# A change to a kernel

A Trainium2 kernel in raw Bass. Each change is traced through the code before it is run; then its result is given, and at the end why.

## The inputs

From the reference program:

~~~python
D_MODEL = 2048
BATCH = 1
SEQ = 512
DEPTH = 2
DEC_BATCH = 8
DEC_SEQ = 1
PAST_LEN = 2048
PAGE_SIZE = 128
HEAD_DIM = 128
H_A = D_MODEL // (2 * HEAD_DIM)
G_A = 2
R_A = H_A // G_A
CMP_BLOCK = 32
CMP_HID = 256
SEL_BLOCK = 64
N_SEL = 16
WINDOW = 512
H_B = D_MODEL // (2 * HEAD_DIM)
G_B = 2
R_B = H_B // G_B
H_IDX = 16
D_IDX = 128
TOPK_MAX = 256
D_CONV = D_MODEL
CONV_W = 3
N_BUCKETS = 32
REL_MAX_DIST = 1024
Q_BLOCK = 128
RMS_EPS = 1e-6
NEG = -1e30
SEL_FORCE = 1e4
N_ATT = (DEPTH + 1) // 2
N_CONV = DEPTH // 2
ATT_SPLIT = (H_A * HEAD_DIM,) + (G_A * HEAD_DIM,) * 6 + (3 * H_A, H_A * HEAD_DIM, H_B * HEAD_DIM, G_B * HEAD_DIM, G_B * HEAD_DIM, H_IDX * D_IDX, H_IDX, D_IDX, H_B * HEAD_DIM)
P_ATT = sum(ATT_SPLIT)
D_ATT_OUT = (H_A + H_B) * HEAD_DIM
kernel_name = 'hybrid_nsa_dsa_shortconv_decoder_step'
~~~

The reference program's inputs, by name, type and shape:

~~~text
x_prompt: float32 [1, 512, 2048]
x_sample: float32 [8, 1, 2048]
cache_nsa_cmp_k: float32 [1, 160, 128, 2, 128]
cache_nsa_cmp_v: float32 [1, 160, 128, 2, 128]
cache_nsa_slc_k: float32 [1, 160, 128, 2, 128]
cache_nsa_slc_v: float32 [1, 160, 128, 2, 128]
state_nsa_win_k: float32 [1, 8, 512, 2, 128]
state_nsa_win_v: float32 [1, 8, 512, 2, 128]
cache_dsa_k: float32 [1, 160, 128, 2, 128]
cache_dsa_v: float32 [1, 160, 128, 2, 128]
cache_dsa_idx_k: float32 [1, 160, 128, 128]
state_conv: float32 [1, 8, 2, 2048]
page_table: int32 [8, 16]
c_prompt: float32 [1, 2048]
c_sample: float32 [8, 2048]
w_ada: float32 [2, 2048, 6144]
b_ada: float32 [2, 6144]
norm_g: float32 [2, 2048]
rel_bias: float32 [32, 16]
w_in_att: float32 [1, 2048, 8360]
w_out_att: float32 [1, 2048, 2048]
cmp_pe_k: float32 [1, 32, 128]
cmp_w1_k: float32 [1, 4096, 256]
cmp_w2_k: float32 [1, 256, 128]
cmp_pe_v: float32 [1, 32, 128]
cmp_w1_v: float32 [1, 4096, 256]
cmp_w2_v: float32 [1, 256, 128]
w_in_conv: float32 [1, 2048, 8192]
conv_w: float32 [1, 3, 2048]
conv_b: float32 [1, 2048]
w_out_conv: float32 [1, 2048, 2048]
final_norm_g: float32 [2048]
~~~

## The kernel

This version passes the check below. Parts that the changes do not touch are left out, as marked.

~~~python
from contextlib import ExitStack, contextmanager
import concourse.bass as bass
from concourse import mybir
F32 = mybir.dt.float32
F32R = mybir.dt.float32r
I32 = mybir.dt.int32
ALU = mybir.AluOpType
ACT = mybir.ActivationFunctionType
AX = mybir.AxisListType.X
P = 128
D = 2048
KT = D // P
T = 512
TT = T // P
NS = 8
# ... lines 16 to 18 left out
G = 2
NH = 8
NI = 16
PAST = 2048
# ... lines 23 to 25 left out
CB = 32
NCB = PAST // CB
# ... lines 28 to 40 left out
C_ID, C_BD8, C_R16, C_BD16, C_END = 0, 128, 136, 152, 160
C_E8 = C_END + 64
# ... lines 43 to 49 left out
O_S, O_C, O_ALL = 0, 2049, 512 + 2049 + 64
# ... lines 51 to 53 left out
        self.nc, self.ctx, self.i, self.o = nc, ctx, ins, outs
        self.stages, self.stage_sems = 0, []
        self.psum = ctx.enter_context(nc.psum_tensor("psum", [P, 8, 512], F32))
    def sb(self, name, shape, dt=F32, ctx=None):
        return (ctx or self.ctx).enter_context(self.nc.sbuf_tensor(name, shape, dt))
# ... lines 59 to 81 left out
        return self.nc.dram_tensor(name, shape, F32, kind="Internal").ap()
# ... lines 83 to 126 left out
def load_weights(k, eng, n, cols, j=0, turns=1):
# ... lines 128 to 133 left out
        self.k, self.bank = k, bank
# ... lines 135 to 158 left out
    def add_bias(self, dve, at, c, j=0):
# ... lines 160 to 163 left out
    def __init__(self, k, layer, ctx, hp=None, buffers=None):
        self.k, self.layer, self.hp = k, layer, hp
        self.at, self.steps = 48 * layer, 0
# ... lines 167 to 240 left out
    nc, ps = k.nc, k.psum
# ... lines 242 to 371 left out
def stage_project(k):
    nc, ps = k.nc, k.psum
# ... lines 374 to 388 left out
    with ExitStack() as ctx:
        k.wh, k.wl = (k.sb(n, [P, 2, KT * P], F32R, ctx) for n in ("w_high0", "w_low0"))
        out = k.sb("pj_out", [P, 4, TC], ctx=ctx)
        hot = k.sb("pj_hot", [32, T], ctx=ctx)
        heads = k.sb("pj_heads", [2 * NH, BREV], ctx=ctx)
        ada = Ada(k, ctx, 4, "1")
        with nc.Block() as block:
# ... lines 396 to 415 left out
            def _(pe):
# ... lines 417 to 434 left out
                def bias():
# ... lines 436 to 476 left out
            def _(dve):
# ... lines 478 to 490 left out
                def bias():
# ... lines 492 to 513 left out
def stage_rows(k):
    nc, ps = k.nc, k.psum
    tile_in, turned, rows_kept, rows_out, table_in = (k.sem(f"rw_{n}") for n in ("tile_in", "turned", "rows_kept", "rows_out", "table_in"))
    pairs = [(KC, "cmp_k"), (VC, "cmp_v"), (KS, "slc_k"), (VS, "slc_v"), (KW, "win_k"), (VW, "win_v"), (KB, "dsa_k"), (VB, "dsa_v"), (KI, "idx_k")]
    with ExitStack() as ctx:
# ... lines 519 to 521 left out
        with nc.Block() as block:
# ... lines 523 to 551 left out
            def _(dve):
                for n, (tile, name) in enumerate(pairs + [(GW, None)]):
                    width = 256 if name and name != "idx_k" else P
                    dve.wait_ge(turned, n + 1)
                    if name:
                        if n >= 2:
                            dve.wait_ge(rows_out, 32 * (n - 1))
                        to, to_s = rows[:, n % 2, :, 0:width], rows_s[:, n % 2, 0:width]
# ... lines 560 to 635 left out
def stage_index_prompt(k):
    nc, ps = k.nc, k.psum
    q_in, mm_done, relu_done, added, step = [k.sem("ip_q_in0"), k.sem("ip_q_in1")], *(k.sem(f"ip_{n}") for n in ("mm", "relu", "added", "step"))
    k_in = k.sem("ip_k_in")
    with ExitStack() as ctx:
# ... lines 641 to 644 left out
        with nc.Block() as block:
# ... lines 646 to 686 left out
            def _(pool):
                pool.wait_ge(added, NI + 2)
# ... lines 689 to 701 left out
def stage_index_sample(k):
    nc, ps = k.nc, k.psum
# ... lines 704 to 706 left out
    with ExitStack() as ctx:
# ... lines 708 to 712 left out
        with nc.Block() as block:
# ... lines 714 to 721 left out
            def _(pe):
# ... lines 723 to 730 left out
                def turn_keys(j2, s):
                    pe.wait_ge(arrived[s % 2], (j2 + s - s % 2) * (8 * PG) + 16 * PG)
                    for c in range(4):
                        pe.wait_ge(kept, j2 * 4 + (4 * s + c + 1))
                        for g in range(4):
                            mm = pe.transpose(ps[:, 5 + c % 2, g * P:(g + 1) * P], pg[:, s % 2, c * 4 + g, :], k.ident)
                        mm.then_inc(turned, 1)
                def add_logits(j2, s):
                    pe.wait_ge(qcopy, j2 + (s + 1))
                    pe.wait_ge(kept, j2 * 4 + (4 * s + 6))
                    for c in range(4):
                        mm = pe.matmul(ps[:, c, :], qs[:, s % 2, :], kt[:, s % 2, c * 512:(c + 1) * 512], start=False, stop=True, skip_group_check=True)
                    mm.then_inc(used, 1)
# ... lines 744 to 754 left out
                pe.matmul(ps[0:NS, 4, 0:1], k.wsel[:, :], rl[:, PAST:PAST + 1], start=True, stop=True).then_inc(scored, 1)
            @block.scalar
            def _(act):
# ... lines 758 to 765 left out
                nc.scalar.activation(rl[:, PAST:PAST + 1], ps[:, 4, 0:1], ACT.Relu).then_inc(relu_done, 1)
            @block.vector
            def _(dve):
# ... lines 769 to 777 left out
                dve.tensor_copy(sc[:, PAST:PAST + 1], ps[0:NS, 4, 0:1]).then_inc(step, 2)
                dve.wait_ge(step, 2)
def stage_compress(k, which):
    nc, ps = k.nc, k.psum
# ... lines 782 to 788 left out
    with ExitStack() as ctx:
# ... lines 790 to 800 left out
        with nc.Block() as block:
            @block.sync
            def _(sp):
# ... lines 804 to 806 left out
                sp.dma_start(xt[:, 1, 0, 0:G * T].rearrange("p (g c) -> p g c", g=G), k.proj[t:t + 2, :, 0:T].rearrange("g p c -> p g c")).then_inc(prompt_in, 16)
# ... lines 808 to 812 left out
            def _(pe):
# ... lines 814 to 817 left out
                pe.transpose(ps[:, 6, 0:CB], pe_n[:, :], k.ident[0:CB, 0:CB]).then_inc(pe_turned, 1)
# ... lines 819 to 863 left out
                pe.matmul(ps[:, 2, CH:2 * CH], k.const[:, C_FIRST:C_FIRST + 1].broadcast_to([P, P]), x[:, :], start=True, stop=True).then_inc(pe_mm, 1)
                pe.matmul(ps[:, 1, 0:CH], k.const[:, C_BLK:C_BLK + P], e[:, :], start=True, stop=True).then_inc(hid, 1)
# ... lines 866 to 872 left out
            def _(act):
                def copy(o, i):
                    return nc.scalar.activation(o, i, ACT.Copy)
                def keep_rows(j2, s, banks):
                    for c in banks:
                        act.wait_ge(turned, j2 * 8 + (8 * s + c + 9))
                        copy(xt[:, s % 2, :, c * 256:(c + 1) * 256], ps[:, 4 + c % 2, :].rearrange("p (g q) -> p g q", g=G)).then_inc(kept, 1)
                def exp(j2, n):
                    act.wait_ge(x_done, j2 + (n + 1))
                    nc.scalar.activation(e[:, :], x[:, :], ACT.Exp, scale=-1.0).then_inc(exp_done, 1)
# ... lines 883 to 906 left out
            def _(dve):
# ... lines 908 to 920 left out
                def pick(j2, n, scores, rounds, picked):
                    W = len(scores)
# ... lines 923 to 952 left out
                for scores, rounds, picked in picks:
                    dve.wait_ge(picked, len(scores) * (2 * rounds * NS + 1))
                if not keys:
                    dve.tensor_scalar(k.mask_s[:, :], k.mask_s[:, :], TAKEN, NEG, ALU.not_equal, ALU.mult).then_inc(done, 1)
                    dve.memset(k.mask[:, off(0):off(1)], 0.0)
                    dve.tensor_scalar(k.mask[:, off(1):off(TT)], k.mask[:, off(1):off(TT)], TAKEN, NEG, ALU.not_equal, ALU.mult).then_inc(done, 1)
# ... lines 959 to 966 stand in the diff
    vnew_in, turned, kept, used, padded, vused, o_kept, o_turned, added = (
        k.sem("at_" + n) for n in ("vnew", "turned", "kept", "used", "padded", "vused", "o_kept", "o_turned", "added"))
    top, maxed, top_all, shifted, topped, exped, summed, sum_all, rated, prob, diag, pt_mm, placed = (
        {kind: k.sem(f"at_{n}_{kind}") for kind in KINDS}
        for n in ("top", "maxed", "top_all", "shifted", "topped", "exp", "summed", "sum_all", "rated", "prob", "diag", "pt", "placed"))
    cs_mm, cs_step, cs_exp, cs_grouped, cs_out, cs_kept = (k.sem(f"cs_{n}") for n in ("mm", "step", "exp", "grouped", "out", "ct_kept"))
    SLOTS = 8
    arrived = [k.sem(f"at_arrived{b}") for b in range(SLOTS)]
    fills = [(kind, kv, f) for kind, kv in PHASES for f in range(NS * INFO[kind][1] // 8)]
    fill_of = {what: n for n, what in enumerate(fills)}
    shows, seen = [], [0] * SLOTS
    for n, (kind, _, _) in enumerate(fills):
        seen[n % SLOTS] += 16 * (2 if kind == "win" else 8)
# ... lines 980 to 989 stand in the diff
        kt = k.sb("at_kt", [P, 2, G, PAST], ctx=ctx)
# ... lines 991 to 997 stand in the diff
        tops = k.sb("at_tops", [2, 4, 32], ctx=ctx)
        pn = k.sb("at_pn", [32, len(KINDS), 2], ctx=ctx)
        pd = k.sb("at_pd", [32, len(KINDS), 2, NS], ctx=ctx)
        cs_p, cs_pt = p[0:NS * NH, 0, 0:2 * NCB].rearrange("r (a n) -> r a n", a=2), p[:, 1, 0:NS * NH]
        cs_st = k.sb("cs_stat", [NS * NH, 4], ctx=ctx)
        best = k.sb("cs_best", [NS * G, 8], ctx=ctx)
        def width(kind):
# ... lines 1005 to 1011 stand in the diff
        def slot(n):
            b = n % SLOTS
            return (k.w[:, b, :] if b < 4 else more[:, b - 4, :]).rearrange("p (a d) -> p a d", d=256)
        def fill(eng, n):
            if n >= SLOTS:
                kind, kv, f = fills[n - SLOTS]
                if kv == 0:
                    eng.wait_ge(turned, chunk0[kind] + 4 * f + 4)
                else:
                    eng.wait_ge(vused, run0[kind] + (2 * f + 2 if kind == "win" else f + 1))
            kind, kv, f = fills[n]
            name = INFO[kind][2 + kv]
            if kind == "win":
# ... lines 1025 to 1028 left out
        with nc.Block() as block:
            @block.sync
            def _(sp):
                for n in range(0, SLOTS, 2):
                    fill(sp, n)
                for i, kind in enumerate(KINDS):
                    src = k.o[INFO[kind][5]]
                    sp.dma_start(vnew[:, i, :], (src[0, :, WIN - 1] if kind == "win" else src[0, :, 0]).rearrange("s g d -> s (g d)")).then_inc(vnew_in, 16)
                for n in range(SLOTS, len(fills), 2):
# ... lines 1038 to 1069 stand in the diff
                        for c in range(4):
# ... lines 1071 to 1099 stand in the diff
                    for c in range(npg // 2):
                        q = chunk0[kind] + s * (npg // 2) + c
                        n = fill_of[kind, 0, (s * npg + 2 * c) // 8]
                        at = (s * npg + 2 * c) % 8
                        if at == 0:
                            pe.wait_ge(arrived[n % SLOTS], shows[n])
                        if q >= 2:
                            pe.wait_ge(kept, q - 1)
                        for g in range(G):
                            for a in range(2):
                                mm = pe.transpose(ps[:, 3 + q % 2, g * 256 + a * P:g * 256 + (a + 1) * P], slot(n)[:, at + a, g * P:(g + 1) * P], k.ident)
                        mm.then_inc(turned, 1)
                def add_logits(kind, s):
                    qp, W, npg = (k.qpa, k.qpb)[INFO[kind][0]], width(kind), INFO[kind][1]
                    pe.wait_ge(kept, chunk0[kind] + (s + 1) * (npg // 2))
                    for g in range(G):
                        for c in range(4):
                            mm = pe.matmul(logits(kind)[32 * c:32 * c + 32, s // 4, :], qp[:, (s * G + g) * 32:(s * G + g + 1) * 32], kt[:, s % 2, g, c * W:(c + 1) * W], start=False, stop=True, skip_group_check=True)
                    mm.then_inc(used, 1)
                def turn_tops(kind):
                    pe.wait_ge(top[kind], 2)
                    pe.transpose(ps[0:2, MISC[kind], 8:8 + P], st[:, KINDS.index(kind), 0, :], k.ident).then_inc(maxed[kind], 1)
                def spread_tops(kind):
                    pe.wait_ge(top_all[kind], 1)
                    pe.matmul(ps[:, MISC[kind], 140:142], tops[:, :, :].rearrange("a c r -> a (c r)"), k.const[0:2, C_ID:C_ID + 2], start=True, stop=True).then_inc(shifted[kind], 1)
                def add_sums(kind):
                    pe.wait_ge(summed[kind], 1)
                    pe.matmul(ps[:, MISC[kind], 144:146], k.const[:, C_SUM:C_SUM + P], st[:, KINDS.index(kind), 2, :], start=True, stop=True).then_inc(sum_all[kind], 1)
                def turn_probabilities(kind):
                    pe.wait_ge(prob[kind], 2)
                    to = logits(kind)
                    for sh in range(2):
                        for b in range(width(kind) // P):
                            mm = pe.transpose(to[:, sh, b * P:(b + 1) * P], p[:, sh, b * P:(b + 1) * P], k.ident)
                    mm.then_inc(pt_mm[kind], 1)
                    pe.wait_ge(diag[kind], 2)
                    for sh in range(2):
                        mm = pe.transpose(ps[0:NS, MISC[kind], 148 + 32 * sh:180 + 32 * sh], pd[:, KINDS.index(kind), sh, :], k.ident[0:32, 0:32])
# ... lines 1138 to 1148 stand in the diff
                            pe.wait_ge(arrived[n % SLOTS], shows[n])
                        at = 32 * (a % 4)
                        mm = pe.matmul(to[at:at + 32], pages_of(kind)[:, s, a, :], slot(n)[:, (s * npg + a) % 8, :], start=(a < 3), stop=(a >= npg - 4))
# ... lines 1152 to 1163 stand in the diff
                        add_values(kind, s)
                        if s:
                            turn_out(kind, s - 1)
                        if beside and s == 0:
                            turn_tops(beside)
                        if beside and s == 1:
                            spread_tops(beside)
                        if beside and s == 4:
                            add_sums(beside)
                        if beside and s == 5:
# ... lines 1174 to 1218 stand in the diff
                    i, W = KINDS.index(kind), width(kind)
                    if i:
                        act.wait_ge(pt_mm[KINDS[i - 1]], 1)
                    act.wait_ge(topped[kind], 1)
                    for sh in range(2):
# ... lines 1224 to 1259 stand in the diff
                    dve.tensor_copy(cs_p[:, 1, :], cs_p[:, 0, :]).then_inc(cs_step, 1)
                    n = 8
                    for c in (slice(0, 1), slice(31, 33)):
                        dve.tensor_scalar(k.msel[:, c], k.msel[:, c], 1e4, None, ALU.add).then_inc(cs_step, 1)
                        n += 1
                    for r in range(2):
                        dve.wait_ge(cs_step, n)
                        settle(k, dve)
                        dve.max(best[:, :], k.msel[:, :]).then_inc(cs_step, 1)
                        dve.wait_ge(cs_step, n + 1)
                        settle(k, dve)
                        dve.match_replace(k.msel[:, :], best[:, :], k.msel[:, :], TAKEN).then_inc(cs_step, 1)
# ... lines 1272 to 1282 stand in the diff
                        dve.wait_ge(used, u - 1)
                    for c in range(tb):
                        q = chunk0[kind] + s * tb + c
                        dve.wait_ge(turned, q + 1)
                        dve.tensor_copy(kt[:, s % 2, :, c * 256:(c + 1) * 256], ps[:, 3 + q % 2, :].rearrange("p (g q) -> p g q", g=G)).then_inc(kept, 1)
                def own_tops(kind):
                    i = KINDS.index(kind)
                    dve.wait_ge(used, (i + 1) * NS)
                    dve.reduce_max(st[:, i, 0, :], logits(kind), AX).then_inc(top[kind], 1)
                    dve.wait_ge(top[kind], 1)
                    dve.tensor_tensor(st[0:32, i, 0, :], st[0:32, i, 0, :], ps[0:32, MISC[kind], 0:2], ALU.max).then_inc(top[kind], 1)
                def all_tops(kind):
                    dve.wait_ge(maxed[kind], 1)
                    dve.tensor_reduce(tops[:, :, :], ps[0:2, MISC[kind], 8:8 + P].rearrange("p (c r) -> p r c", c=4).unsqueeze(1).broadcast_to([2, 4, 32, 4]), AX, ALU.max).then_inc(top_all[kind], 1)
                def shifts(kind):
                    dve.wait_ge(shifted[kind], 1)
                    dve.tensor_scalar(st[:, KINDS.index(kind), 1, :], ps[:, MISC[kind], 140:142], -1.0, None, ALU.mult).then_inc(topped[kind], 1)
                def sums(kind):
                    i = KINDS.index(kind)
                    dve.wait_ge(exped[kind], 4)
                    dve.tensor_tensor(st[0:32, i, 2, :], st[0:32, i, 2, :], pn[:, i, :], ALU.add).then_inc(summed[kind], 1)
                def probabilities(kind):
                    i, W, gate = KINDS.index(kind), width(kind), INFO[kind][6]
                    rate = st[:, i, 3, :]
                    dve.wait_ge(sum_all[kind], 1)
                    dve.reciprocal(rate, ps[:, MISC[kind], 144:146]).then_inc(rated[kind], 1)
                    dve.wait_ge(rated[kind], 1)
                    if gate is not None:
                        dve.tensor_tensor(rate, rate, k.ga_4[:, :, gate], ALU.mult).then_inc(rated[kind], 1)
                        dve.wait_ge(rated[kind], 2)
                    for sh in range(2):
                        dve.tensor_scalar(p[:, sh, 0:W], p[:, sh, 0:W], st[:, i, 3, sh:sh + 1], None, ALU.mult).then_inc(prob[kind], 1)
                    dve.tensor_tensor(pn[:, i, :], pn[:, i, :], st[0:32, i, 3, :], ALU.mult).then_inc(diag[kind], 1)
                    dve.wait_ge(diag[kind], 1)
                    dve.tensor_tensor(pd[:, i], k.const[0:32, C_OWN:C_OWN + 2 * NS].rearrange("p (a s) -> p a s", a=2), pn[:, i, :].unsqueeze(2).broadcast_to([32, 2, NS]), ALU.mult).then_inc(diag[kind], 1)
                def place(kind):
                    i, npg = KINDS.index(kind), INFO[kind][1]
# ... lines 1320 to 1340 stand in the diff
                        own, to = heads(ps[:, OUT[kind], g * NS * NH:(g + 1) * NS * NH]), heads(k.oS[:, mixer, :])
                        if kind == "dsa":
                            dve.tensor_copy(to, own).then_inc(added, 1)
                        else:
                            dve.tensor_tensor(to, own, to, ALU.add).then_inc(added, 1)
                def keep_outs(kind, beside):
                    for s in range(NS):
                        if beside and s == 0:
                            own_tops(beside)
                        keep_out(kind, s)
                        if beside and s == 0:
                            all_tops(beside)
                        if beside and s == 1:
                            shifts(beside)
                        if beside and s == 3:
# ... lines 1356 to 1388 stand in the diff
    A = mixer == 0
    branches = [(KS, "slc_v_p"), (KW, "win_v_p")] if A else [(KB, "dsa_v_p")]
    NB = len(branches)
    HG = NH // G
    units = [(r, i, br) for r in range(HG) for i in range(TT) for br in range(NB)]
    U = len(units)
    UH = U // HG
    SL = 2 if A else 4
    names = ("in0", "in1", "in2", "in3", "scaled", "qk", "added", "neg", "exp", "recip", "prob", "turned", "kept", "pv", "head", "fin", "ez", "zstep",
             "cqk", "cstep", "csub", "cexp", "cprob", "cturned", "ckept", "cmask", "vc", "zrecip")
    sems = [k.sem("pa_" + n) for n in names]
    in0, in1, in2, in3, scaled, qk, added, neg, exped, recip, prob, turned, kept, pv, head, fin, ez, zstep, cqk, cstep, csub, cexp, cprob, cturned, ckept, cmask_set, vc_out, zrecip = sems
# ... lines 1401 to 1403 left out
    tag = "AB"[mixer]
    DP, DT, DV, ring = 1, 2, 3, 4
    ZP = 4 if A else 2
    with ExitStack() as ctx:
# ... lines 1408 to 1422 left out
        with nc.Block() as block:
            @block.sync
            def _(sp):
                if A:
                    for g in range(G):
                        sp.dma_start(k.vcmp_rows[g], k.vcmp[g * NCB:g * NCB + 16, 0, :]).then_inc(vc_out, 16)
# ... lines 1429 to 1444 left out
            def _(pe):
                pe.sem_inc(added, 2)
# ... lines 1447 to 1451 left out
                with pe.Fori(0, G) as g:
                    for t in range(U + DV):
                        if t < U:
# ... lines 1455 to 1462 left out
                            pe.wait_ge(added, g * U + (t + 1))
# ... lines 1464 to 1493 left out
            def _(act):
                def scale_q(g, r):
                    act.wait_ge(arrived[r % SL], g * (HG // SL * 16 * loads) + 16 * loads * (r // SL + 1))
                    nc.scalar.activation(hq[:, r % SL, :], hq[:, r % SL, :], ACT.Copy, scale=SCALE).then_inc(scaled, 1)
                def exp_z(r):
                    nc.scalar.activation(e[:, r % SL, :], hz[:, r % SL, :], ACT.Exp, scale=-1.0).then_inc(ez, 1)
                with act.Fori(0, G) as g:
                    scale_q(g, 0)
                    exp_z(0)
                    for t in range(U + DT):
                        if t < U:
# ... lines 1505 to 1512 left out
                            nc.scalar.activation(sc[:, t % ring, 0:n], sc[:, t % ring, 0:n], ACT.Exp, bias=st[:, t % ring, 1:2], accum_out=st[:, t % ring, 2:3]).then_inc(exped, 1)
                            if A and t % UH == 0:
                                act.wait_ge(csub, g * HG + (r + 2))
                                nc.scalar.activation(lc[:, :, :], lc[:, :, :], ACT.Exp).then_inc(cexp, 1)
                        if t >= DT:
                            v = t - DT
                            r, i, br = units[v]
                            if A and v % UH == 0:
                                act.wait_ge(cturned, g * HG + (r + 1))
                                nc.scalar.activation(pc[:, :], ps[0:16, 7, :], ACT.Copy).then_inc(ckept, 1)
# ... lines 1523 to 1525 left out
                            nc.scalar.activation(pt[:, v % ring, 0:P * (i + 1)], ps[:, 2 + v % 2, 0:P * (i + 1)], ACT.Copy).then_inc(kept, 1)
            @block.vector
            def _(dve):
                def logits(g, t):
# ... lines 1530 to 1535 left out
                    bias = ht[:, r % SL, T - n:T]
                    if A:
                        settle(k, dve)
                        dve.tensor_tensor_reduce(s, ps[:, t % 2, 0:n], bias, 1.0, TAKEN, ALU.add, ALU.max, st[:, t % ring, 0:1]).then_inc(added, 1)
                        dve.wait_ge(added, g * U + (t + 3))
                    else:
                        dve.tensor_tensor(s, ps[:, t % 2, 0:n], bias, ALU.add).then_inc(added, 1)
                        dve.wait_ge(added, g * U + (t + 3))
# ... lines 1544 to 1547 left out
                def probabilities(g, t):
                    r, i, br = units[t]
                    s = sc[:, t % ring, 0:P * (i + 1)]
                    dve.wait_ge(exped, g * U + (t + 1))
                    dve.reciprocal(st[:, t % ring, 3:4], st[:, t % ring, 2:3]).then_inc(recip, 1)
                    dve.wait_ge(recip, g * U + (t + 1))
                    if A:
                        gate = k.gw[:, i, bass.ds(g * (3 * HG) + (3 * r + 1 + br), 1)]
                        dve.tensor_scalar(s, s, st[:, t % ring, 3:4], gate, ALU.mult, ALU.mult).then_inc(prob, 1)
                    else:
                        dve.tensor_scalar(s, s, st[:, t % ring, 3:4], None, ALU.mult).then_inc(prob, 1)
# ... lines 1559 to 1564 left out
                def compressed_logits(g, r):
# ... lines 1566 to 1575 left out
                    dve.reduce_max(cs[:, 0, :], lc[:, :, :], AX).then_inc(cstep, 1)
                    dve.wait_ge(cstep, at + 7)
                    dve.tensor_tensor(lc[:, :, :], lc[:, :, :], cs[:, 0, :].unsqueeze(2).broadcast_to([P, TT, 16]), ALU.subtract).then_inc(csub, 1)
                def compressed_probabilities(g, r):
# ... lines 1580 to 1583 left out
                    dve.tensor_reduce(cs[:, 1, :], lc[:, :, :], AX, ALU.add).then_inc(cstep, 1)
# ... lines 1585 to 1591 left out
                    dve.tensor_tensor(lc[:, :, :], lc[:, :, :], cs[:, 3, :].unsqueeze(2).broadcast_to([P, TT, 16]), ALU.mult).then_inc(cprob, 1)
# ... lines 1593 to 1647 left out
class Out:
# ... lines 1649 to 1708 left out
    def updates(self, dve, between=None):
        k, sp_, t0, layer, t_ = self.k, self.sp_, self.t0, self.layer, self.t
        sums = self.norm.sq
        def update(s, j=0):
# ... lines 1713 to 1722 left out
        def add(s, j=0):
# ... lines 1724 to 1791 left out
    nc, ps = k.nc, k.psum
# ... lines 1793 to 2000 left out
        k.const = k.sb("const", [P, C_ALL])
        k.ident = k.const[:, C_ID:C_ID + P]
# ... lines 2003 to 2034 left out
            k.hot = k.sb("hot", [32, O_ALL - T], ctx=layer0)
            with k.stage():
                stage_rows(k)
            k.sT = k.sb("sT", [P, GW, NS], ctx=layer0)
            k.qpa, k.qpb = k.sb("qpa", [P, NS * G * 32 + 32], ctx=layer0), k.sb("qpb", [P, NS * G * 32 + 32], ctx=layer0)
# ... lines 2040 to 2043 left out
            k.oS = k.sb("oS", [P, 2, NS * NH], ctx=layer0)
            k.kcmp, k.vcmp = k.sb("kcmp", [P, NS + 1, P], ctx=layer0), k.sb("vcmp", [P, NS + 1, P], ctx=layer0)
            with ExitStack() as sample:
                k.mask_s = k.sb("mask_s", [NS, PAST + 1], ctx=sample)
                k.hct = k.sb("hct", [P, CH], ctx=sample)
                k.msel = k.sb("msel", [NS * G, 33], ctx=sample)
                k.tabs = k.sb("tabs", [32, 2, NS * NH], ctx=sample)
# ... lines 2051 to 2083 left out
def shape_constants():
# ... lines 2085 to 2104 left out
    hot = np.zeros((32, O_ALL), np.float32)
# ... lines 2106 to 2124 left out
~~~

## The check

Each version is built for the chip and then run in the instruction-level simulator with its race detector on. The run must end, and the outputs must be finite and agree with the reference within bounds. A version can fail by a data race, a semaphore race, a deadlock, NaN or inf, wrong values, a read of memory that it has not written, or a refusal by the build. The simulator fills memory that was never written with NaN and refuses most reads of bytes that still belong to an earlier tile.

## Change 1, to the kernel above

~~~diff
--- before.py
+++ after.py
@@ -959,8 +959,8 @@
                 dve.wait_ge(done, NS + 1 if keys else NS + 3)
 def stage_attend_samples(k):
     nc, ps = k.nc, k.psum
-    KINDS = ("slc", "dsa", "win")
-    PHASES = (("slc", 0), ("dsa", 0), ("slc", 1), ("win", 0), ("dsa", 1), ("win", 1))
+    KINDS, VALUES = ("win", "slc", "dsa"), ("slc", "win", "dsa")
+    PHASES = [(kind, 0) for kind in KINDS] + [(kind, 1) for kind in VALUES]
     INFO = {"slc": (0, PG, "cache_nsa_slc_k", "cache_nsa_slc_v", KS, "slc_v_s", 1),
             "win": (0, WIN // P, "state_nsa_win_k", "state_nsa_win_v", KW, "win_v_s", 2),
             "dsa": (1, PG, "cache_dsa_k", "cache_dsa_v", KB, "dsa_v_s", None)}
@@ -980,10 +980,12 @@
         shows.append(seen[n % SLOTS])
     chunk0, run0, total, runs_all = {}, {}, 0, 0
     for kind in KINDS:
-        chunk0[kind], run0[kind] = total, runs_all
+        chunk0[kind] = total
         total += NS * INFO[kind][1] // 2
+    for kind in VALUES:
+        run0[kind] = runs_all
         runs_all += NS * (1 if kind == "win" else 2)
-    MISC, OUT = {"slc": 2, "dsa": 7, "win": 2}, {"slc": 0, "dsa": 5, "win": 0}
+    MISC, OUT = {"slc": 2, "dsa": 7, "win": 7}, {"slc": 0, "dsa": 5, "win": 1}
     CS_STEPS = 14
     with ExitStack() as ctx:
         more = k.sb("at_slots", [P, SLOTS - 4, 2048], ctx=ctx)
@@ -991,7 +993,7 @@
         p = k.sb("at_p", [P, 2, 512], ctx=ctx)
         pts_all = k.sb("at_pts", [P, NS, PG, 32], ctx=ctx)
         pts_win = k.sb("at_ptw", [P, NS, WIN // P, 32], ctx=ctx)
-        pns = k.sb("at_pns", [NS, NS, 32], ctx=ctx)
+        pns = k.sb("at_pns", [NS, 2, NS, 32], ctx=ctx)
         vnew = k.sb("at_vn", [NS, len(KINDS), 256], ctx=ctx)
         o = k.sb("at_o", [P, 2, 256], ctx=ctx)
         st = k.sb("at_st", [P, len(KINDS), 4, 2], ctx=ctx)
@@ -1005,7 +1007,7 @@
             return INFO[kind][1] * P // 4
         def logits(kind):
             if kind == "win":
-                return ps[:, 1, 0:256].rearrange("p (a n) -> p a n", a=2)
+                return ps[:, 7, 256:512].rearrange("p (a n) -> p a n", a=2)
             return ps[:, 0:2, :] if kind == "slc" else ps[:, 5:7, :]
         def pages_of(kind):
             return pts_win if kind == "win" else pts_all
@@ -1038,32 +1040,38 @@
                     fill(sp, n)
             @block.gpsimd
             def _(pool):
-                pool.memset(pns[:, :, :], 0.0).then_inc(padded, 1)
+                pool.memset(pns[:, :, :, :], 0.0).then_inc(padded, 1)
                 pool.memset(pts_all[:, :, :, :], 0.0).then_inc(padded, 1)
                 pool.memset(pts_win[:, :, :, :], 0.0).then_inc(padded, 1)
                 pool.wait_ge(padded, 3)
             @block.tensor
             def _(pe):
+                def start_new(kind):
+                    mixer, ktile = INFO[kind][0], INFO[kind][4]
+                    qp, to = (k.qpa, k.qpb)[mixer], ps[0:32, MISC[kind], :]
+                    pe.matmul(to[:, 0:2], k.tabs[:, mixer, 0:32], k.hot[:, O_S + PAST:O_S + PAST + 1].broadcast_to([32, 2]), start=True, stop=True)
+                    if kind == "dsa":
+                        for sh in range(2):
+                            pe.matmul(to[:, sh:sh + 1], k.const[0:NS, C_E8 + 32 * sh:C_E8 + 32 * sh + 32], k.mask_s[:, PAST:PAST + 1], start=False, stop=True, skip_group_check=True)
+                    for s in range(NS):
+                        for g in range(G):
+                            pe.matmul(to[:, s // 4:s // 4 + 1], qp[:, (s * G + g) * 32:(s * G + g + 1) * 32], k.sT[:, ktile + g, s:s + 1], start=False, stop=True, skip_group_check=True)
                 def start_logits(kind):
                     mixer, W = INFO[kind][0], width(kind)
                     hot0 = O_S + PAST - 4 * W
                     tab = k.tabs[:, mixer, 0:32]
                     to = logits(kind)
                     if kind == "win":
-                        pe.wait_ge(placed["slc"], 9)
                         for c in range(4):
                             pe.matmul(to[32 * c:32 * c + 32], tab, k.hot[:, hot0 + c * W:hot0 + (c + 1) * W].unsqueeze(1).broadcast_to([32, 2, W]), start=True, stop=True)
                     else:
                         for sh in range(2):
                             for c in range(4):
                                 pe.matmul(to[32 * c:32 * c + 32, sh, :], tab, k.hot[:, hot0 + c * W:hot0 + (c + 1) * W], start=True, stop=True)
-                    pe.matmul(ps[0:32, MISC[kind], 0:2], tab, k.hot[:, O_S + PAST:O_S + PAST + 1].broadcast_to([32, 2]), start=True, stop=True)
                     if kind == "dsa":
                         for sh in range(2):
                             for c in range(4):
                                 pe.matmul(to[32 * c:32 * c + 32, sh, :], k.const[0:NS, C_E8 + 32 * sh:C_E8 + 32 * sh + 32], k.mask_s[:, c * W:(c + 1) * W], start=False, stop=True, skip_group_check=True)
-                        for sh in range(2):
-                            pe.matmul(ps[0:32, MISC[kind], sh:sh + 1], k.const[0:NS, C_E8 + 32 * sh:C_E8 + 32 * sh + 32], k.mask_s[:, PAST:PAST + 1], start=False, stop=True, skip_group_check=True)
                 def add_selection():
                     to = logits("slc")
                     for sh in range(2):
@@ -1071,29 +1079,24 @@
                             pe.matmul(to[32 * c:32 * c + 32, sh, :], k.const[0:NS * G, C_RT + 32 * sh:C_RT + 32 * sh + 32], k.msel[:, c * 8:(c + 1) * 8].unsqueeze(2).broadcast_to([NS * G, 8, 64]), start=False, stop=True, skip_group_check=True)
                     for sh in range(2):
                         pe.matmul(ps[0:32, MISC["slc"], sh:sh + 1], k.const[0:NS * G, C_RT + 32 * sh:C_RT + 32 * sh + 32], k.msel[:, 32:33], start=False, stop=True, skip_group_check=True)
-                def add_new(kind):
-                    qp, ktile = (k.qpa, k.qpb)[INFO[kind][0]], INFO[kind][4]
-                    for s in range(NS):
-                        for g in range(G):
-                            pe.matmul(ps[0:32, MISC[kind], s // 4:s // 4 + 1], qp[:, (s * G + g) * 32:(s * G + g + 1) * 32], k.sT[:, ktile + g, s:s + 1], start=False, stop=True, skip_group_check=True)
                 def compressed_logits():
                     pe.wait_ge(cs_step, 1)
-                    pe.matmul(ps[0:NS * NH, 3, 0:NCB], k.tabs[:, 0, :], k.hot[:, O_C:O_C + NCB], start=True, stop=True)
+                    pe.matmul(ps[0:NS * NH, 5, 0:NCB], k.tabs[:, 0, :], k.hot[:, O_C:O_C + NCB], start=True, stop=True)
                     for n in range(NS * G):
                         at = n // (4 * G) * 32
-                        mm = pe.matmul(ps[at:at + 32, 3, 0:NCB], k.qpa[:, n * 32:(n + 1) * 32], k.kcmp[:, n // G + 1, (n % G) * NCB:(n % G + 1) * NCB], start=False, stop=True, skip_group_check=True)
+                        mm = pe.matmul(ps[at:at + 32, 5, 0:NCB], k.qpa[:, n * 32:(n + 1) * 32], k.kcmp[:, n // G + 1, (n % G) * NCB:(n % G + 1) * NCB], start=False, stop=True, skip_group_check=True)
                     mm.then_inc(cs_mm, 1)
                 def compressed_groups():
                     pe.wait_ge(cs_step, 5)
-                    pe.matmul(ps[0:NS * G, 4, 0:NCB], k.const[0:NS * NH, C_R16:C_R16 + NS * G], cs_p[:, 0, :], start=True, stop=True).then_inc(cs_grouped, 1)
+                    pe.matmul(ps[0:NS * G, 6, 0:NCB], k.const[0:NS * NH, C_R16:C_R16 + NS * G], cs_p[:, 0, :], start=True, stop=True).then_inc(cs_grouped, 1)
                 def compressed_outputs():
                     pe.wait_ge(cs_step, 8)
-                    pe.transpose(ps[:, 3, 0:NS * NH], cs_p[:, :, :].rearrange("r a n -> r (a n)"), k.ident[0:NS * NH, 0:NS * NH]).then_inc(cs_out, 1)
+                    pe.transpose(ps[:, 5, 0:NS * NH], cs_p[:, :, :].rearrange("r a n -> r (a n)"), k.ident[0:NS * NH, 0:NS * NH]).then_inc(cs_out, 1)
                     pe.wait_ge(cs_kept, 1)
                     for n in range(NS * G):
                         s, g = n // G, n % G
                         at = s * NH + g * 4
-                        mm = pe.matmul(ps[:, 4 - g, 256 + at:256 + at + 4], k.vcmp[g * NCB:(g + 1) * NCB, s + 1, :], cs_pt[g * NCB:(g + 1) * NCB, at:at + 4], start=True, stop=True)
+                        mm = pe.matmul(ps[:, 6 - g, 256 + at:256 + at + 4], k.vcmp[g * NCB:(g + 1) * NCB, s + 1, :], cs_pt[g * NCB:(g + 1) * NCB, at:at + 4], start=True, stop=True)
                     mm.then_inc(cs_out, 1)
                 def turn_keys(kind, s):
                     npg = INFO[kind][1]
@@ -1138,11 +1141,11 @@
                     mm.then_inc(pt_mm[kind], 1)
                 def add_values(kind, s):
                     i, npg = KINDS.index(kind), INFO[kind][1]
-                    v = i * NS + s
+                    v = VALUES.index(kind) * NS + s
                     if v >= 2:
                         pe.wait_ge(o_kept, v - 1)
                     to = ps[:, 3 + v % 2, 0:256]
-                    pe.matmul(to[96:128], pns[:, s, :], vnew[:, i, :], start=True, stop=False)
+                    pe.matmul(to[96:128], pns[:, int(kind == "win"), s, :], vnew[:, i, :], start=True, stop=False)
                     for a in range(npg):
                         n = fill_of[kind, 1, (s * npg + a) // 8]
                         if (s * npg + a) % 8 == 0:
@@ -1152,12 +1155,19 @@
                         if a % 8 == 7 or a == npg - 1:
                             mm.then_inc(vused, 1)
                 def turn_out(kind, s):
-                    pe.wait_ge(o_kept, KINDS.index(kind) * NS + s + 1)
-                    if kind == "win" and s == 0:
-                        pe.wait_ge(added, 2)
+                    pe.wait_ge(o_kept, VALUES.index(kind) * NS + s + 1)
                     for g in range(G):
                         mm = pe.matmul(ps[:, OUT[kind], (g * NS + s) * NH:(g * NS + s + 1) * NH], o[:, s % 2, g * P:(g + 1) * P], k.const[:, C_S4:C_S4 + NH], start=True, stop=True)
                     mm.then_inc(o_turned, 1)
+                def beside_keys(kind, s):
+                    if s == 1:
+                        turn_tops(kind)
+                    if s == 2:
+                        spread_tops(kind)
+                    if s == 5:
+                        add_sums(kind)
+                    if s == 6:
+                        turn_probabilities(kind)
                 def values(kind, beside):
                     pe.wait_ge(placed[kind], 3 if kind == "win" else 9)
                     for s in range(NS):
@@ -1174,45 +1184,42 @@
                             turn_probabilities(beside)
                     turn_out(kind, NS - 1)
                 compressed_logits()
+                start_new("win")
+                start_logits("win")
+                turn_keys("win", 0)
+                for s in range(1, NS):
+                    turn_keys("win", s)
+                    add_logits("win", s - 1)
+                    if s == 1:
+                        compressed_groups()
+                    if s == 2:
+                        start_new("slc")
+                        start_logits("slc")
+                    if s == 4:
+                        compressed_outputs()
+                turn_keys("slc", 0)
+                add_logits("win", NS - 1)
+                pe.wait_ge(cs_step, CS_STEPS + 2)
                 start_logits("dsa")
-                add_new("dsa")
-                compressed_groups()
-                start_logits("slc")
-                add_new("slc")
-                compressed_outputs()
-                pe.wait_ge(cs_step, CS_STEPS + 2)
-                turn_keys("slc", 0)
                 add_selection()
                 for s in range(1, NS):
                     turn_keys("slc", s)
                     add_logits("slc", s - 1)
+                    beside_keys("win", s)
                 turn_keys("dsa", 0)
                 add_logits("slc", NS - 1)
+                pe.wait_ge(placed["win"], 3)
+                start_new("dsa")
                 for s in range(1, NS):
                     turn_keys("dsa", s)
                     add_logits("dsa", s - 1)
-                    if s == 1:
-                        turn_tops("slc")
-                    if s == 2:
-                        spread_tops("slc")
-                    if s == 5:
-                        add_sums("slc")
-                    if s == 6:
-                        turn_probabilities("slc")
+                    beside_keys("slc", s)
                 add_logits("dsa", NS - 1)
                 pe.wait_ge(vnew_in, 16 * len(KINDS))
                 pe.wait_ge(padded, 3)
                 values("slc", "dsa")
-                start_logits("win")
-                add_new("win")
-                pe.wait_ge(o_kept, NS)
-                turn_keys("win", 0)
-                for s in range(1, NS):
-                    turn_keys("win", s)
-                    add_logits("win", s - 1)
-                add_logits("win", NS - 1)
-                values("dsa", "win")
                 values("win", None)
+                values("dsa", None)
             @block.scalar
             def _(act):
                 def exponentials(kind):
@@ -1224,36 +1231,38 @@
                         nc.scalar.activation(p[:, sh, 0:W], logits(kind)[:, sh, :], ACT.Exp, bias=st[:, i, 1, sh:sh + 1], accum_out=st[:, i, 2, sh:sh + 1]).then_inc(exped[kind], 1)
                     for sh in range(2):
                         nc.scalar.activation(pn[:, i, sh:sh + 1], ps[0:32, MISC[kind], sh:sh + 1], ACT.Exp, bias=st[0:32, i, 1, sh:sh + 1]).then_inc(exped[kind], 1)
-                after = {fill_of["dsa", 0, 5] + 6: "slc", fill_of["slc", 1, 3] + 6: "dsa", fill_of["dsa", 1, 3] + 6: "win"}
+                after = {fill_of["slc", 0, 5] + 6: "win", fill_of["dsa", 0, 5] + 6: "slc", fill_of["slc", 1, 3] + 6: "dsa"}
                 for n in range(1, len(fills), 2):
                     fill(act, n)
                     if n == 1:
                         act.wait_ge(cs_step, 3)
-                        nc.scalar.activation(cs_p[:, 0, :], ps[0:NS * NH, 3, 0:NCB], ACT.Exp, bias=cs_st[:, 1:2], accum_out=cs_st[:, 2:3]).then_inc(cs_exp, 1)
-                    if n == 3:
+                        nc.scalar.activation(cs_p[:, 0, :], ps[0:NS * NH, 5, 0:NCB], ACT.Exp, bias=cs_st[:, 1:2], accum_out=cs_st[:, 2:3]).then_inc(cs_exp, 1)
+                    if n == 7:
                         act.wait_ge(cs_out, 1)
-                        nc.scalar.activation(cs_pt[:, :], ps[:, 3, 0:NS * NH], ACT.Copy).then_inc(cs_kept, 1)
+                        nc.scalar.activation(cs_pt[:, :], ps[:, 5, 0:NS * NH], ACT.Copy).then_inc(cs_kept, 1)
                     if n in after:
                         exponentials(after[n])
             @block.vector
             def _(dve):
-                def compressed():
+                def compressed_tops():
                     R = NS * NH
                     for m in range(2):
                         ins = dve.tensor_copy(k.tabs[:, m, :].rearrange("p (s h) -> p s h", h=NH), k.table[:, m * NH:(m + 1) * NH].unsqueeze(1).broadcast_to([32, NS, NH]))
                     ins.then_inc(cs_step, 1)
                     dve.wait_ge(cs_mm, 1)
-                    dve.reduce_max(cs_st[:, 0:1], ps[0:R, 3, 0:NCB], AX).then_inc(cs_step, 1)
+                    dve.reduce_max(cs_st[:, 0:1], ps[0:R, 5, 0:NCB], AX).then_inc(cs_step, 1)
                     dve.wait_ge(cs_step, 2)
                     dve.tensor_scalar(cs_st[:, 1:2], cs_st[:, 0:1], -1.0, None, ALU.mult).then_inc(cs_step, 1)
+                def compressed_probabilities():
                     dve.wait_ge(cs_exp, 1)
                     dve.reciprocal(cs_st[:, 3:4], cs_st[:, 2:3]).then_inc(cs_step, 1)
                     dve.wait_ge(cs_step, 4)
                     dve.tensor_scalar(cs_p[:, 0, :], cs_p[:, 0, :], cs_st[:, 3:4], None, ALU.mult).then_inc(cs_step, 1)
                     dve.memset(k.msel[:, :], 0.0).then_inc(cs_step, 1)
+                def selection():
                     dve.wait_ge(cs_grouped, 1)
                     dve.wait_ge(cs_step, 6)
-                    dve.tensor_reduce(k.msel[:, 0:NCB // 2], ps[0:NS * G, 4, 0:NCB].rearrange("p (n r) -> p n r", r=2), AX, ALU.add).then_inc(cs_step, 1)
+                    dve.tensor_reduce(k.msel[:, 0:NCB // 2], ps[0:NS * G, 6, 0:NCB].rearrange("p (n r) -> p n r", r=2), AX, ALU.add).then_inc(cs_step, 1)
                     dve.wait_ge(cs_step, 7)
                     dve.tensor_scalar(cs_p[:, 0, :], cs_p[:, 0, :], k.ga_s[:, 0:1], None, ALU.mult).then_inc(k.s_gated, 1)
                     dve.wait_ge(k.s_gated, 1)
@@ -1272,11 +1281,13 @@
                         n += 2
                     dve.wait_ge(cs_step, n)
                     dve.tensor_scalar(k.msel[:, :], k.msel[:, :], TAKEN, NEG, ALU.not_equal, ALU.mult)
+                def compressed_outputs():
+                    R = NS * NH
                     dve.wait_ge(cs_out, 2)
                     for g in range(G):
                         def cols(t):
                             return t.rearrange("p (s h) -> p s h", h=NH)[:, :, g * 4:(g + 1) * 4]
-                        dve.tensor_copy(cols(k.oS[:, 0, :]), cols(ps[:, 4 - g, 256:256 + R])).then_inc(cs_step, 1)
+                        dve.tensor_copy(cols(k.oS[:, 0, :]), cols(ps[:, 6 - g, 256:256 + R])).then_inc(cs_step, 1)
                 def keep_keys(kind, s):
                     tb, u = INFO[kind][1] // 2, KINDS.index(kind) * NS + s
                     if u >= 2:
@@ -1320,21 +1331,22 @@
                     kb = npg // 4
                     dve.wait_ge(padded, 3)
                     dve.wait_ge(pt_mm[kind], 1)
-                    dve.wait_ge(vused, run0[kind])
+                    if kind == "dsa":
+                        dve.wait_ge(vused, run0["win"])
                     for sh in range(2):
                         for b in range(kb):
                             dve.tensor_copy(pages_of(kind)[:, 4 * sh:4 * sh + 4, b:npg:kb, 0:NH], logits(kind)[:, sh, b * P:(b + 1) * P].rearrange("p (c s h) -> p s c h", c=4, h=NH)).then_inc(placed[kind], 1)
                     dve.wait_ge(pt_mm[kind], 2)
-                    dve.tensor_copy(pns[:, :, 0:NH], ps[0:NS, MISC[kind], 148:212].rearrange("p (s h) -> p s h", h=NH)).then_inc(placed[kind], 1)
+                    dve.tensor_copy(pns[:, int(kind == "win"), :, 0:NH], ps[0:NS, MISC[kind], 148:212].rearrange("p (s h) -> p s h", h=NH)).then_inc(placed[kind], 1)
                 def keep_out(kind, s):
-                    v = KINDS.index(kind) * NS + s
+                    v = VALUES.index(kind) * NS + s
                     dve.wait_ge(vused, run0[kind] + (s + 1) * (1 if kind == "win" else 2))
                     if v >= 2:
                         dve.wait_ge(o_turned, v - 1)
                     dve.tensor_copy(o[:, s % 2, :], ps[:, 3 + v % 2, 0:256]).then_inc(o_kept, 1)
                 def add_out(kind):
                     i, mixer = KINDS.index(kind), INFO[kind][0]
-                    dve.wait_ge(o_turned, (i + 1) * NS)
+                    dve.wait_ge(o_turned, (VALUES.index(kind) + 1) * NS)
                     for g in range(G):
                         def heads(t):
                             return t.rearrange("p (s h) -> p s h", h=NH)[:, :, g * 4:(g + 1) * 4]
@@ -1356,33 +1368,41 @@
                             sums(beside)
                         if beside and s == 4:
                             probabilities(beside)
-                compressed()
+                def beside_keys(kind, s):
+                    if s == 0:
+                        own_tops(kind)
+                    if s == 1:
+                        all_tops(kind)
+                    if s == 2:
+                        shifts(kind)
+                    if s == 4:
+                        sums(kind)
+                    if s == 5:
+                        probabilities(kind)
+                    if s == 6:
+                        place(kind)
+                compressed_tops()
+                for s in range(NS):
+                    keep_keys("win", s)
+                    if s == 0:
+                        compressed_probabilities()
+                    if s == 1:
+                        selection()
+                    if s == 5:
+                        compressed_outputs()
                 for s in range(NS):
                     keep_keys("slc", s)
+                    beside_keys("win", s)
                 for s in range(NS):
                     keep_keys("dsa", s)
-                    if s == 0:
-                        own_tops("slc")
-                    if s == 1:
-                        all_tops("slc")
-                    if s == 2:
-                        shifts("slc")
-                    if s == 4:
-                        sums("slc")
-                    if s == 5:
-                        probabilities("slc")
-                    if s == 6:
-                        place("slc")
+                    beside_keys("slc", s)
                 keep_outs("slc", "dsa")
                 place("dsa")
                 add_out("slc")
-                for s in range(NS):
-                    keep_keys("win", s)
-                keep_outs("dsa", "win")
-                place("win")
-                add_out("dsa")
                 keep_outs("win", None)
                 add_out("win")
+                keep_outs("dsa", None)
+                add_out("dsa")
                 dve.wait_ge(added, 6)
 def stage_attend_prompt(k, mixer):
     nc, ps = k.nc, k.psum
~~~

### Trace

**Step 1. The diff, hunk by hunk.**
- Constants: KINDS becomes (win, slc, dsa), VALUES (slc, win, dsa). PHASES runs win, slc, dsa keys, then values.
- `chunk0` follows KINDS and `run0` follows VALUES. MISC win moves from 2 to 7, OUT win from 0 to 1.
- `pns` gains a dimension of 2. Win logits move to bank 7, columns 256:512. The pool memset follows.
- PE: `start_new` replaces `add_new` and the MISC part of `start_logits`. The wait on `placed["slc"]` goes. Compressed work moves from banks 3/4 to 5/6.
- `add_values` and `turn_out` count by VALUES. The wait on `added` goes. `beside_keys` is new, and the main sequence is reordered.
- ACT: new `after` map. The copy into `cs_pt` moves to n == 7.
- DVE: `compressed` is split in four. `place` waits on `vused` only for dsa. `keep_out` and `add_out` count by VALUES, with a new main order.

**Step 2. Counters.** Chunks are win 8·4/2 = 16, slc 64, dsa 64, so `chunk0` is 0, 16, 80. Value runs are slc 16, win 8, dsa 16, so `run0` is 0, 16, 24. PE turns keys as win, slc, dsa and runs values as slc, win, dsa, which agrees with `turned`, `kept`, `used`, `vused` and `o_kept`. Fills are win 0–3, slc 4–19, dsa 20–35, slc values 36–51, win 52–55, dsa 56–71. `after` gives 9+6 = 15, 25+6 = 31 and 39+6 = 45, all odd, so ACT reaches each.

**Step 3. Can the compressed part deadlock?** PE waits for `cs_step` 1, runs the logits, then win keys 0 and 1. DVE makes steps 2 and 3 and keeps win 0. ACT at n = 1 waits for step 3. DVE then makes 4, 5, 6, and PE at s = 1 has its step 5. DVE's `selection` follows `keep_keys("win", 1)`, whose chunks PE turned before `compressed_groups()`. It reaches 14: 7, 8, two additions on the forced columns to 10, four in two rounds. PE's outputs at s = 4 need 8, and `cs_kept` comes from ACT at n = 7, before which no fill waits. DVE's two copies at s = 5 make 16 = `CS_STEPS + 2`. No cycle there.

**Step 4. Banks 5 and 6.** Does `start_logits("dsa")` overwrite compressed results? `pe.wait_ge(cs_step, CS_STEPS + 2)` stands directly before it, and the two last increments belong to the copies out of banks 6 and 5. Inside the compressed part, bank 6 columns 256 up are written after step 8, past the reduce at step 7. Bank 5 is rewritten after `cs_kept`.

**Step 5. Accumulation bits in bank 7.** The Trainium skill's PSUM page states that a first matmul clears the bits of the whole bank over its quadrants. `start_logits("win")` at c = 0 clears those of MISC columns 0:2, but `start_new("win")` has already added all of its terms. Later win logits use start=False, and `turn_tops("win")` comes after `add_logits("win", NS - 1)`. For dsa, logits and MISC are in different banks. For slc, `add_selection` adds in banks 0–2, where nothing restarts in between. The sums survive.

**Step 6. Win softmax beside slc keys.** `keep_keys("slc", 0)` has u = 8 and waits for `used` 7, given by `add_logits("win", 6)`. `own_tops("win")` waits for 8, given after `turn_keys("slc", 0)`. At s = 2 `topped` arrives. ACT at n = 15 has filled slc f = 11, enough through s = 5, and DVE needs `exped` at s = 4. `p` still held `cs_p` and `cs_pt`, but `topped` follows PE's spread matmul, issued after the compressed outputs. Progress and `p` are safe.

**Step 7. Does every pair on bank 7 have an order?** Through tops, maxima, shifts, exponentials and sums, each engine waits for the former's increment. In `turn_probabilities("win")`, W = 128 gives one block per half. Two transposes go to `to[:, sh, ...]`, bank 7 columns 256:512, then `mm.then_inc(pt_mm[kind], 1)`. PE next executes `pe.wait_ge(diag[kind], 2)` and transposes `pd` into `ps[0:NS, MISC[kind], 148 + 32 * sh:...]`, which is bank 7, partitions 0–7, before the second `pt_mm` increment.

DVE gave `diag` 2 in `probabilities("win")` at s = 5. At s = 6 it runs `place`: `dve.wait_ge(pt_mm[kind], 1)`, then two `tensor_copy` reads of `logits(kind)[:, sh, ...]`, bank 7, partitions 0–127. It waits for `pt_mm` 2 only afterwards.

So when `pt_mm` reaches 1, PE's wait on `diag` is already met. PE's writes at columns 148:212 and DVE's reads at 256:512 are both released. Does any line order them? PE waits for `placed["win"]` only later, before `start_new("dsa")`. DVE's `pt_mm` 2 stands behind the reads. The bytes differ, but the bank and quadrant 0 are the same. The PSUM page says a TensorE write and a VectorE read collide even on disjoint columns. Before the change win logits were in bank 1 and MISC in 2; slc (0, 1 against 2) and dsa (5, 6 against 7) keep that separation.

**Step 8. Remaining places.** `start_new("dsa")` reuses MISC after `placed["win"]` 3, equal to 2·1 + 1. Dsa probabilities overwrite `pts_all` and `pns[:, 0]` after `vused` 16, when all slc runs are finished. Win uses its own half of `pns`. `turn_out("win")` writes bank 1 after `placed["slc"]` 9, while `add_out("slc")` reads bank 0, so the removed wait on `added` has no pair left. Dsa outputs go to bank 5 after `placed["dsa"]` 9. `pns` grows by 1 KiB; the total cannot be formed here.

**Step 9. Weighing.** Counts, deadlock and accumulation hold. One pair has no order: the `pd` transposes into bank 7 against `place("win")` reading bank 7. The lack of order holds on every schedule, though the bytes do not overlap, so detection rests on bank granularity. The forecast is a PSUM bank conflict reported as a race; should only bytes count, the rest would probably pass.

Verdict before the run: it fails with a data race (chance of passing: 23 in 100).

### Result

The version failed with a data race.

~~~text
PsumBankConflict: PSUM bank conflict (core 0): DVE READ(psum) and the earlier PE WRITE(psum) both use PSUM bank 7, partitions 0-31, and nothing orders them: the earlier instruction is PE instruction #9022 and engine DVE is only synchronized with PE instructions through #9020.
Prior Instruction I-10134 :  PE Matmult out=[dt.float32@psum_set+3764:[[4096, 8], [1, 32]]] in=[dt.float32@const_set:[[570, 32], [1, 32]], dt.float32@at_pd_set+8:[[48, 32], [1, 8]]] start_tensor_calc=True stop_tensor_calc=True is_transpose=True tile_size=(32, 32) tile_position=(0, 0)  update:S[at_pt_win_9]++1
Current Instruction I-13211 : DVE TensorCopy wait:S[at_pt_win_9]>=1 out=[dt.float32@at_ptw_set:[[1024, 128], [32, 16], [1, 8]]] in=[dt.float32@psum_set+3840:[[4096, 128], [8, 4], [32, 4], [1, 8]]]  update:S[at_placed_win_9]++1
~~~

## Trying a fix

Step 7 found this fault: psum_set+3764 is column 180 of bank 7, the `sh = 1` transpose of `pd`, PE #9022; psum_set+3840 is column 256, read by `place("win")` after `pt_mm` 1, hence #9020. The read needs `pt_mm` 2.

~~~diff
--- before.py
+++ after.py
@@ -1331,5 +1331,5 @@
                     kb = npg // 4
                     dve.wait_ge(padded, 3)
-                    dve.wait_ge(pt_mm[kind], 1)
+                    dve.wait_ge(pt_mm[kind], 2)
                     if kind == "dsa":
                         dve.wait_ge(vused, run0["win"])
~~~

The second increment sits on the last `pd` transpose, so every PE write to bank 7 precedes the reads in `place("win")`; `placed["win"]` 3 already holds back `start_new("dsa")`. No cycle arises: DVE gives `diag` 2 in `probabilities` before `place` for all three kinds. The later wait for 2 becomes redundant. The remaining risk is a second fault in the slc or dsa phases that the early stop hid; bank and counter orders there recount clean. Chance of passing: 85 in 100.

The patched version passed the check.

The pass confirms that waiting for `pt_mm` 2 ends the reported conflict, and no later fault showed; the patched version was not run on a chip. The patch cures the pair for win and adds more order than needed for slc and dsa, whose logits and `MISC` lie in different banks. The redundant second wait could go. The change's order stays.

## Why change 1 failed

The rule is in the Trainium skill's PSUM page: two engines may not touch one bank and 32-partition quadrant at once, whatever the columns.

In the passing kernel the same waits were harmless, because win logits lay in bank 1 and its `MISC` in bank 2. On a chip, overlap would raise `PSUM_COLLISION`, and the page says colliding reads mostly return wrong data; whether they overlap in time is not run.

The trace in hindsight. Step 7 decided it, and it holds. Recounted and equal: `chunk0` 0, 16, 80; `run0` 0, 16, 24; `after` 15, 31, 45; `cs_step` 16 before `start_logits("dsa")`; 1 KiB more for `pns`. The result settles step 9's doubt whether disjoint bytes count: the checker goes by bank and partitions. The patched version's pass supports the closings on deadlock and accumulation in the simulator.

To carry over. When a change moves two PSUM regions into one bank, check every wait between two engines' accesses to them, reads and writes alike, again by bank and quadrant; a wait for the first of two increments may have been enough only while the regions lay in different banks.
